# A change to a kernel

A Trainium2 kernel in Tile. Each change is traced through the code before it is run; then its result is given, and at the end why.

## The inputs

From the reference program:

~~~python
D_MODEL = 1024
BATCH = 1
SEQ = 512
DEPTH = 1
HEAD_DIM = 64
N_Q_HEADS = 8
N_KV_HEADS = 2
GQA_GROUP = N_Q_HEADS // N_KV_HEADS
D_ATTN = N_Q_HEADS * HEAD_DIM
D_KV = N_KV_HEADS * HEAD_DIM
N_CONV_GROUPS = 8
D_CONV = D_MODEL - D_ATTN
D_MIX = D_ATTN + D_CONV
D_IN = D_ATTN + 2 * D_KV + 3 * D_CONV
WINDOW = 128
BLOCK = 128
CONV_WIDTH = 3
D_FF = 2816
ROPE_THETA = 10000.0
EPS = 1e-6
N_MOD = 6
DEPTH_2 = 2
N_MIXERS = 2
CHUNK = 64
RMS_EPS = 1e-6
RWKV_HEAD = 64
RWKV_HEADS = D_MODEL // RWKV_HEAD
DECAY_LORA = max(32, int(round(1.8 * D_MODEL ** 0.5 / 32)) * 32)
A_LORA = max(32, int(round(1.8 * D_MODEL ** 0.5 / 32)) * 32)
GATE_LORA = max(32, int(round(0.6 * D_MODEL ** 0.8 / 32)) * 32)
GN_EPS = 64e-5
N_SHIFT_MIX = 6
SGU_BLOCK = 128
D_SGU = D_MODEL
SGU_GROUPS = 8
SGU_GROUP_DIM = D_SGU // SGU_GROUPS
LN_EPS = 1e-5
D_FF_2 = -(-8 * D_MODEL // (3 * 256)) * 256
N_A = (DEPTH_2 + 1) // N_MIXERS + (0 if N_MIXERS == 2 else 0)
N_B = DEPTH_2 // N_MIXERS
def setup_inputs(seed=0):
    out = dict(first_inputs(seed))
    for name, value in second_inputs(seed + 1).items():
        if name != "x":
            out[name + "_2"] = value
    return out
def setup_inputs(seed=0):
    import zlib
    import numpy as np
    out = dict(_drawn_inputs(seed))
    spreads = {}
    factors = {'attn_sinks': 3.502, 'ffn_conv_b': 6.948, 'sgu_b_in_2': 4.075, 'sgu_ln_b_2': 7.987}
    for name, (base, spread) in spreads.items():
        noise = np.random.default_rng([zlib.crc32(name.encode()), seed]).standard_normal(out[name].shape)
        drawn = base * np.exp(spread * noise) if base else spread * noise
        out[name] = __import__('jax').numpy.asarray(drawn.astype(out[name].dtype))
    for name, factor in factors.items():
        out[name] = (out[name] * factor).astype(out[name].dtype)
    return out
~~~

## The kernel

This version passes the check below. Parts that the changes do not touch are left out, as marked.

~~~python
import math
from collections import deque
from contextlib import ExitStack
import numpy as np
import concourse.bass as bass
import concourse.tile as tile
from concourse import mybir
F32 = mybir.dt.float32
F32R = mybir.dt.float32r
I32 = mybir.dt.int32
AF = mybir.ActivationFunctionType
ALU = mybir.AluOpType
AX = mybir.AxisListType
P = 128
T = 512
NB = 4
D = 1024
KD = 8
FF = 2816
RE = math.exp(-0.5)
TWO_PI = 2.0 * math.pi
def _round_bits(v, bits):
    m, e = math.frexp(v)
    return math.ldexp(round(m * (1 << bits)) / (1 << bits), e)
# ... lines 25 to 28 left out
NBIG = 16
NCH = 3
AHEAD = 1
YG = 12
MAGIC = 1.5 * 2.0**23
C_ID = 0
C_INV = 128
C_SEL = 136
C_MRW = 144
C_MAT = C_MRW + 384
C_LEV = C_MAT + 256
C_BD = C_LEV + 128
C_END = C_BD + 128
# ... lines 42 to 63 left out
ROWS = [
# ... lines 65 to 69 left out
COL = {}
NCOL = 0
# ... lines 72 to 74 left out
def build(ctx, tc, I, out):
    nc = tc.nc
    V, S, G, TE = nc.vector, nc.scalar, nc.gpsimd, nc.tensor
    cst = ctx.enter_context(tc.tile_pool(name="cst", bufs=1))
    hxp = ctx.enter_context(tc.tile_pool(name="hxp", bufs=8))
    midp = ctx.enter_context(tc.tile_pool(name="midp", bufs=1))
    padp = ctx.enter_context(tc.tile_pool(name="padp", bufs=8))
    sml = ctx.enter_context(tc.tile_pool(name="sml", bufs=6))
    reg = {}
    def open_psum(sizes):
        if "psum" in reg:
            reg["psum"].close()
        x = ExitStack()
        reg["psum"] = x
        for tag, bufs in sizes.items():
            reg[tag] = x.enter_context(tc.tile_pool(name=f"ps_{tag}", bufs=bufs, space=bass.MemoryType.PSUM, reuse_waits="tile"))
    ctx.callback(lambda: reg["psum"].close())
    open_psum({"mm": 4, "sm": 3, "pq": 1})
    def PT(tag, name, shape=None):
        return reg[tag].tile(shape or [P, T], F32, tag=tag, name=name)
    def HX(name):
        return hxp.tile([P, T], F32, tag="hx", name=name)
    def open_region(name, nbig, raw=4, hl=5, wp=True):
        x = ExitStack()
        reg["x"] = x
        reg["big"] = x.enter_context(tc.tile_pool(name=f"big{name}", bufs=nbig, reuse_waits="tile"))
        if wp:
            open_wp(name, raw, hl)
    def open_wp(name, raw=4, hl=5):
        reg["wp"] = reg["x"].enter_context(tc.tile_pool(name=f"wp{name}", bufs=hl, reuse_waits="tile"))
        reg["raw"] = raw
    ctx.callback(lambda: reg["x"].close())
    open_region("a", NBIG, raw=3)
    def open_side(name):
        if "side" in reg:
            reg.pop("side").close()
        if name:
            reg["side"] = ExitStack()
            reg["sp"] = reg["side"].enter_context(tc.tile_pool(name=name, bufs=1, side="right", reuse_waits="tile"))
    ctx.callback(lambda: open_side(None))
    open_side("sda")
    def TS(tag, bufs, name, dt=F32, shape=None):
        return reg["sp"].tile(shape or [P, T], dt, tag=tag, name=name, bufs=bufs)
    def T2(name, dt=F32, shape=None):
        return reg["big"].tile(shape or [P, T], dt, tag="t", name=name)
    def TX(tag, bufs, name, dt=F32, shape=None):
        return reg["big"].tile(shape or [P, T], dt, tag=tag, name=name, bufs=bufs)
    def PM(name, shape=None):
        return PT("mm", name, shape)
    def PS(name, shape=None):
        return PT("sm", name, shape)
    def PQ(name, shape=None):
        return PT("pq", name, shape)
    def small(name, n, bufs=None):
        return sml.tile([P, n], F32, tag=f"s{n}", name=name)
    colsf = cst.tile([P, NCOL], F32, name="cols")
    nc.sync.dma_start(out=colsf, in_=I["cols"])
    con = cst.tile([P, C_END], F32, name="con")
# ... lines 133 to 136 left out
    ones = cst.tile([P, P], F32, name="ones")
    V.memset(ones, 1.0)
    mhalf = cst.tile([P, 8], F32, name="mhalf")
    V.memset(mhalf, -0.5)
    xk = []
    for b in range(NB):
        row = []
        for c in range(2):
            t_ = HX(f"x{b}{c}")
            nc.sync.dma_start(out=t_, in_=I["x"][b * P : (b + 1) * P, c * 512 : (c + 1) * 512])
            row.append(t_)
        xk.append(row)
    cact = cst.tile([P, 8], F32, name="cact")
    S.activation(out=cact, in_=colsf[:, COL["c"] : COL["c"] + 8], func=AF.Silu)
    def col(name, i=0):
        o = COL[name] + i
        return colsf[:, o : o + 1]
    def split(src, name):
        hi = T2(name + "h", F32R)
        lo = T2(name + "l", F32R)
        S.copy(hi, src)
        V.tensor_tensor(out=lo, in0=src, in1=hi, op=ALU.subtract)
        return hi, lo
    def wchunk(W, k0, nk, c0, ncol, name, rows=P, off=0):
        raw = reg["wp"].tile([P, nk, ncol], F32, tag="raw", name=name + "r", bufs=reg["raw"])
        w = max(ncol, P)
        hi = reg["wp"].tile([P, nk, w], F32R, tag="hi", name=name + "h")
        lo = reg["wp"].tile([P, nk, w], F32R, tag="lo", name=name + "l")
        if rows == P:
            src = W[k0 * P : (k0 + nk) * P, c0 : c0 + ncol].rearrange("(k p) c -> p k c", p=P)
            nc.sync.dma_start(out=raw, in_=src)
        else:
            nc.sync.dma_start(out=raw[:rows, 0, :], in_=W[k0 : k0 + rows, c0 : c0 + ncol])
        if w > ncol:
            for z in (hi, lo):
# ... lines 172 to 175 left out
        cs = slice(off, off + ncol)
        S.copy(hi[:rows, :, cs], raw[:rows])
        V.tensor_tensor(out=lo[:rows, :, cs], in0=raw[:rows], in1=hi[:rows, :, cs], op=ALU.subtract)
        return hi, lo
    def dense(hs, W, c0, name, ncol=256, k0=0, swap=False):
        nk = len(hs)
        nm = max(1, ncol // P)
        if swap:
            pss = [PM(f"{name}p{m}", [P, 2, 256]) for m in range(2)]
        else:
            pss = [PM(f"{name}p{m}") for m in range(nm)]
        if swap:
# ... lines 188 to 210 left out
    HALF = (slice(0, 256), slice(256, 512))
    def dense_multi(specs, post, name, halves=False, pre=None):
# ... lines 213 to 231 left out
        if halves:
            for sl in HALF:
                for i in range(len(specs)):
                    for kc in range(0, nk, 4):
                        block(i, kc, sl)
        else:
            for kc in range(0, nk, 4):
                if pre:
# ... lines 240 to 242 left out
    def rpow(v, name, n=NB):
        r = small(name, n)
        G.tensor_tensor(out=r, in0=v, in1=mhalf[:, :n], op=ALU.pow)
        return r
    def mean_pow(s0, s1, d, eps, name, n=1):
        v = small(name + "v", n)
        V.tensor_tensor(out=v, in0=s0, in1=s1, op=ALU.add)
        V.tensor_scalar(out=v, in0=v, scalar1=1.0 / d, scalar2=eps, op0=ALU.mult, op1=ALU.add)
        return rpow(v, name + "r", n)
    def square_sum(src, acc):
        junk = TX("junk", 1, "junk")
        S.activation(out=junk, in_=src, func=AF.Square, accum_out=acc)
    def diag(r, name):
        t_ = sml.tile([P, P], F32, tag="diag", name=name, bufs=4)
        V.tensor_scalar(out=t_, in0=ident, scalar1=r, scalar2=None, op0=ALU.mult)
        return t_
    def to_features(src, ds, blocks, evac, name):
        w = len(blocks) * P
        sl = slice(blocks[0] * P, blocks[0] * P + w)
        for kp in range(4):
            ps = PS(f"{name}{kp}", [P, 2, 256])
            for j in range(2):
                k = 2 * kp + j
                for i, b in enumerate(blocks):
                    TE.matmul(ps[:, j, i * P : (i + 1) * P], src[b][k // 4][:, (k % 4) * P : (k % 4 + 1) * P], ds[b], start=True, stop=True)
            for j in range(2):
                evac(2 * kp + j, ps[:, j, :w], sl)
    def produce(fs, W, k0, post, name, last=False, pre=None):
        nk = len(fs)
        nw = W.shape[0] // P
        for c in range(2):
            pss = [PM(f"{name}{c}p{b}") for b in range(NB)]
            ws = {}
            for blocks in ((0,), (1,), (2,), (3,)) if last and c else (range(NB),):
                for kc in range(0, nk, 2):
                    n = min(2, nk - kc)
# ... lines 279 to 293 left out
    def bcast(r, name, w=NB):
        R = PS(name, [P, w * P])
        for b in range(w):
            TE.matmul(R[:, b * P : (b + 1) * P], r[:, b : b + 1].to_broadcast([P, P]), ident, start=True, stop=True)
        return R
    def mod_row(i, name):
        o = []
        for c in range(2):
            R = bcast(modT[:, i * 8 + c * 4 : i * 8 + c * 4 + 4], f"{name}{c}")
            t_ = TA(f"{name}row{c}")
            S.copy(t_, R)
            o.append(t_)
        return o
    def rowb(ap, name, alloc=T2):
        o = [alloc(f"{name}{q}") for q in range(2)]
        for q in range(2):
            nc.scalar.dma_start(out=o[q], in_=ap[q * 512 : (q + 1) * 512].unsqueeze(0).to_broadcast([P, 512]))
        return o
    def mmacc(acc, src, first):
        if first:
            S.activation(out=acc, in_=src, func=AF.Square)
        else:
            sq = TS("cq", 2, "sq")
            S.activation(out=sq, in_=src, func=AF.Square)
            G.tensor_tensor(out=acc, in0=acc, in1=sq, op=ALU.add)
    def rstd(acc, d, eps, name):
        ps = PS(name + "s", [P, NB])
        for b in range(NB):
            TE.matmul(ps[:, b : b + 1], acc[:, b * P : (b + 1) * P], ones[:, 0:1], start=True, stop=True)
        v = small(name + "v", NB)
        V.tensor_scalar(out=v, in0=ps, scalar1=1.0 / d, scalar2=eps, op0=ALU.mult, op1=ALU.add)
        return rpow(v, name + "r")
    modT = cst.tile([P, 48], F32, name="modT")
    ada = I["ada_w"]
    def TA(name, shape=None):
        return reg["big"].tile(shape or [P, T], F32, tag="ada", name=name, bufs=8)
    def ada_chunk(g, pe=0):
        ps = PQ(f"psada{g}", [P, 2])
        raws = []
        for kk in range(4):
            raw = TA(f"ada{g}_{kk}", [P, 2, 256])
            nc.sync.dma_start(out=raw, in_=ada[kk * 256 : (kk + 1) * 256, g * 256 : (g + 1) * 256].rearrange("(k p) c -> p k c", p=P))
            raws.append(raw)
        va = reg["big"].tile([P, 256], F32, tag="adav", name=f"adav{g}", bufs=2)
        for k in range(KD - pe):
            src, ck = raws[k // 2][:, k % 2, :], cact[:, k : k + 1]
            if k == 0:
                V.tensor_scalar(out=va, in0=src, scalar1=ck, scalar2=None, op0=ALU.mult)
            else:
                V.scalar_tensor_tensor(out=va, in0=src, scalar=ck, in1=va, op0=ALU.mult, op1=ALU.add)
        for q in range(2):
# ... lines 345 to 350 left out
    def mod(i, k):
        return modT[:, i * 8 + k : i * 8 + k + 1]
    gs1 = cst.tile([P, 8], F32, name="gs1")
    gs2 = cst.tile([P, 8], F32, name="gs2")
# ... lines 355 to 365 left out
        t_ = TS("A", 8, f"xn{k}")
        S.copy(t_, ps)
        xn.append(t_)
    def affine_split(src, s, sh, hi, lo, eng, name):
        t_ = TS(*reg["at"], name)[:, : src.shape[-1]]
        S.activation(out=hi, in_=src, func=AF.Identity, scale=s, bias=sh)
        V.tensor_scalar(out=t_, in0=src, scalar1=s, scalar2=sh, op0=ALU.mult, op1=ALU.add)
        eng.tensor_tensor(out=lo, in0=t_, in1=hi, op=ALU.subtract)
    reg["at"] = ("ptx", 2)
    hs = []
    for q in range(4):
# ... lines 377 to 380 left out
        for k in range(2 * q, 2 * q + 2):
            hi, lo = T2(f"h1_{k}h", F32R), T2(f"h1_{k}l", F32R)
            affine_split(xn[k], gs1[:, k : k + 1], mod(SH1, k), hi, lo, G if k % 2 else V, f"h1_{k}t")
            hs.append((hi, lo))
    ang, n_, t_, u_ = [TS("rope", 4, f"rope{i}") for i in range(4)]
# ... lines 386 to 417 left out
    def kvq_post(i, m, ps, sl):
        if i:
            qT[m] = rope(ps, col("b_in", m), f"q{m}")
        elif m:
            S.activation(out=vT, in_=ps, func=AF.Identity, bias=col("b_in", 5))
        else:
            kvp.append(rope(ps, col("b_in", 4), "k", 0.125))
    vT = TS("ptx", 2, "vT")
# ... lines 426 to 429 left out
        t_ = TS("kd", 3, f"kd{g}")
# ... lines 431 to 438 left out
    sinkb = cst.tile([P, 8], F32, name="sinkb")
    nc.scalar.dma_start(out=sinkb, in_=I["attn_sinks"].to_broadcast([P, 8]))
    nsink = cst.tile([P, 8], F32, name="nsink")
    V.tensor_scalar(out=nsink, in0=sinkb, scalar1=-1.0, scalar2=None, op0=ALU.mult)
    amask = con[:, C_MAT : C_MAT + 256]
    ssa = cst.tile([P, 2, NB], F32, name="ssa")
    yat = [TS("A", 8, f"yat{n}", shape=[P, 8, 64]) for n in range(NB)]
    def attn_scores(n, g):
        nk = 256 if n else 128
        mx = small(f"mx{n}{g}", 4)
        mk = amask[:, 256 - nk : 256].unsqueeze(1).to_broadcast([P, 2, nk])
# ... lines 450 to 492 left out
    def attn_start():
        if units:
            flight.append(attn_scores(*units.pop(0)))
    def attn_step():
        if flight:
            attn_pv(*flight.pop(0))
            attn_start()
    def pad_tile(name, npad):
        t_ = padp.tile([P, 516], F32, tag="pad", name=name)
        if npad:
            G.memset(t_[:, 0:npad], 0.0)
        return t_
# ... lines 505 to 508 left out
    def q_post(i, m, ps, sl):
        qT[2 + m] = rope(ps, col("b_in", 2 + m), f"q{2 + m}")
    dense_multi([(hs, w_in, 256, 0)], q_post, "q1")
    later = list(range(8, 20))
    def ada_two():
        for _ in range(2):
            if later:
                ada_chunk(later.pop(0))
    for cg in range(2):
# ... lines 518 to 521 left out
        for m in range(2):
            t_ = pad_tile(f"gb{cg}{m}", 0)[:, 0:T]
            S.activation(out=t_, in_=pss[m], func=AF.Identity, bias=col("b_in", 6 + 2 * cg + m))
            gbt.append(t_)
# ... lines 526 to 529 left out
        for m in range(2):
            j = 2 * cg + m
            pt = pad_tile(f"cp{j}", 2)
            V.scalar_tensor_tensor(out=pt[:, 2 : 2 + T], in0=pss[m], scalar=col("b_in", 14 + j), in1=gbt[m], op0=ALU.add, op1=ALU.mult)
            t_ = TS("A", 8, f"cv{j}")
# ... lines 535 to 550 left out
    def mix_norm(kc):
        if kc == 0:
            R = bcast(rstd(cacc, 512, 1e-6, "rc"), "Rc")
# ... lines 554 to 571 left out
    def two_sums(name):
        t_ = cst.tile([P, NB, 2], F32, name=name)
        return t_
# ... lines 575 to 579 left out
    def wo_post(b, c, ps):
        t_ = TS("wot", 2, "wot")
        V.tensor_tensor(out=t_, in0=ps, in1=g1row[c], op=ALU.mult)
        (V if c else G).tensor_tensor(out=xk[b][c], in0=xk[b][c], in1=t_, op=ALU.add)
        square_sum(xk[b][c], sx1[:, b, c : c + 1])
        if c == 0:
            return
        ds1[b] = diag(mean_pow(sx1[:, b, 0:1], sx1[:, b, 1:2], D, 1e-6, f"n2{b}"), f"n2d{b}")
        if b % 2:
            to_features(xk, ds1, (b - 1, b), lambda k, ps, sl: affine_split(ps, gs2[:, k : k + 1], mod(SH2, k), hs[k][0][:, sl], hs[k][1][:, sl], G if k % 2 else V, f"h2_{k}t"), f"n2t{b}")
    produce(ysp, I["w_o"], 4, wo_post, "wo", last=True, pre=lambda kc: mix_norm(kc) if kc in (0, 4) else None)
    FSPLIT = [(0, 8), (8, 16), (16, 22)]
    def ffn(hs, Wg, go, Wu, uo, Wd, act, post, name, mid=None):
        for hf, (f0, f1) in enumerate(FSPLIT):
            fs = []
            for f in range(f0, f1, 2):
                gt = []
                def ev(i, m, ps, sl):
                    if sl.stop < T:
                        return
                    if i == 0:
                        gt.append(act(ps, f + m))
                    else:
                        V.tensor_tensor(out=gt[m], in0=ps, in1=gt[m], op=ALU.mult)
                        fs.append(split(gt[m], f"{name}f{f + m}"))
                if f == 0:
                    dense_multi([(hs, Wg, go, 0), (hs, Wu, uo, 0)], ev, f"{name}a", halves=True)
                else:
                    dense_multi([(hs, Wg, go + f * P, 0)], ev, f"{name}g{f}")
                    dense_multi([(hs, Wu, uo + f * P, 0)], lambda i, m, ps, sl: ev(1, m, ps, sl), f"{name}u{f}")
# ... lines 610 to 612 left out
    def act_conv(ps, f):
        gp = pad_tile(f"gp{f}", 2)
        S.copy(gp[:, 2 : 2 + T], ps)
        t_ = TS("gt", 4, f"gt{f}")
        V.tensor_scalar(out=t_, in0=gp[:, 2 : 2 + T], scalar1=col("ffn_conv_w", 44 + f), scalar2=col("ffn_conv_b", f), op0=ALU.mult, op1=ALU.add)
        V.scalar_tensor_tensor(out=t_, in0=gp[:, 1 : 1 + T], scalar=col("ffn_conv_w", 22 + f), in1=t_, op0=ALU.mult, op1=ALU.add)
        V.scalar_tensor_tensor(out=t_, in0=gp[:, 0:T], scalar=col("ffn_conv_w", f), in1=t_, op0=ALU.mult, op1=ALU.add)
        S.activation(out=t_, in_=t_, func=AF.Silu)
        return t_
    def act_silu(ps, f):
        t_ = T2(f"gs{f}")
        S.activation(out=t_, in_=ps, func=AF.Silu)
        return t_
    ng = lambda i, j, k: col("norm_gains_2", (i * 4 + j) * 8 + k)
    xdr = nc.dram_tensor("xspill", (NB, 2, P, 512), F32).ap()
    hp_ = []
    fgg = cst.tile([P, 8], F32, name="fgg")
    V.tensor_tensor(out=fgg, in0=colsf[:, COL["final_norm_g"] : COL["final_norm_g"] + 8], in1=colsf[:, COL["norm_gains_2"] : COL["norm_gains_2"] + 8], op=ALU.mult)
    omix = cst.tile([P, 48], F32, name="omix")
    V.tensor_scalar(out=omix, in0=colsf[:, COL["rwkv_mix_2"] : COL["rwkv_mix_2"] + 48], scalar1=-1.0, scalar2=1.0, op0=ALU.mult, op1=ALU.add)
    mk = []
    fgrow = rowb(I["final_norm_g"], "fg", TA)
    sxf, sxg = two_sums("sxf"), two_sums("sxg")
    dsf = {}
    g2row = []
    def mid1(f):
        if f < 8:
            ada_chunk(20 + f // 2)
        if f == 6:
            g2row.extend(mod_row(G2, "g2"))
    def hp_evac(k, ps, sl):
        if sl.start == 0:
            hp_.append(pad_tile(f"hp{k}", 1))
            mk.append((T2(f"mk{k}h", F32R), T2(f"mk{k}l", F32R)))
        S.activation(out=hp_[k][:, 1 + sl.start : 1 + sl.stop], in_=ps, func=AF.Copy, scale=fgg[:, k : k + 1])
        mix(1, k, TS("mxt", 2, f"mkt{k}"), *mk[k], G if k % 2 else V, sl)
    def mix(c, k, t_, hi, lo, eng, sl=slice(0, T)):
        i = c * 8 + k
        S.activation(out=t_[:, sl], in_=hp_[k][:, sl], func=AF.Copy, scale=col("rwkv_mix_2", i))
        V.scalar_tensor_tensor(out=t_[:, sl], in0=hp_[k][:, 1 + sl.start : 1 + sl.stop], scalar=omix[:, i : i + 1], in1=t_[:, sl], op0=ALU.mult, op1=ALU.add)
        S.copy(hi[:, sl], t_[:, sl])
        eng.tensor_tensor(out=lo[:, sl], in0=t_[:, sl], in1=hi[:, sl], op=ALU.subtract)
    def post1(hf, b, c, ps):
        t_ = TA("wdt")
        x = xk[b][c]
        last = hf == 2 and c
        V.tensor_tensor(out=t_, in0=ps, in1=g2row[c], op=ALU.mult)
        (V if last else G).tensor_tensor(out=x, in0=x, in1=t_, op=ALU.add)
        if hf < 2:
            return
        square_sum(x, sxf[:, b, c : c + 1])
        t_ = TA("xg")
        (V if last else G).tensor_tensor(out=t_, in0=x, in1=fgrow[c], op=ALU.mult)
        square_sum(t_, sxg[:, b, c : c + 1])
        if c == 0:
            return
        rf = mean_pow(sxf[:, b, 0:1], sxf[:, b, 1:2], D, 1e-6, f"rf{b}")
        v = small("rhv", 1)
        V.tensor_tensor(out=v, in0=sxg[:, b, 0:1], in1=sxg[:, b, 1:2], op=ALU.add)
        for _ in range(2):
            V.tensor_tensor(out=v, in0=v, in1=rf, op=ALU.mult)
        V.tensor_scalar(out=v, in0=v, scalar1=1.0 / D, scalar2=1e-6, op0=ALU.mult, op1=ALU.add)
        rh = rpow(v, f"rh{b}", 1)
        V.tensor_tensor(out=rh, in0=rh, in1=rf, op=ALU.mult)
        dsf[b] = diag(rh, f"rhd{b}")
        if b % 2:
            to_features(xk, dsf, (b - 1, b), hp_evac, f"hpt{b}")
        for q in range(2):
            t_ = TS("x2", 2, f"x2{b}{q}")
            V.scalar_tensor_tensor(out=t_, in0=xk[b][q], scalar=rf, in1=fgrow[q], op0=ALU.mult, op1=ALU.mult)
            nc.scalar.dma_start(out=xdr[b, q], in_=t_)
    ffn(hs, I["w_up"], 0, I["w_up"], FF, I["w_down"], act_conv, post1, "f1", mid=mid1)
    kdr = nc.dram_tensor("kspill", (KD, P, T), F32).ap()
    rdr = nc.dram_tensor("rspill", (KD, P, T), F32).ap()
    vdr = nc.dram_tensor("vspill", (P, NB, D), F32).ap()
    gdr = nc.dram_tensor("gspill", (KD, P, T), F32).ap()
    adr = nc.dram_tensor("arspill", (KD, 2, P, 2, 2, P), F32).ap()
    bdr = nc.dram_tensor("bespill", (KD, P, NB, P), F32).ap()
    hdr = nc.dram_tensor("khspill", (KD, P, NB, P), F32).ap()
    nds = nc.dram_tensor("n2spill", (KD, 2, NB, P + 1, P), F32).ap()
    ndr = nds[:, :, :, 0:P, :]
    BS = 32
    NBK = P // BS
    NP_ = 16 * NBK
    dtt = nc.dram_tensor("dt", (2, 2, 2 * NP_, BS, BS), F32).ap()
    wr = I["rwkv_w_rkv_2"]
    nka = cst.tile([P, 8], F32, name="nka")
    V.tensor_scalar(out=nka, in0=colsf[:, COL["rwkv_k_a_2"] : COL["rwkv_k_a_2"] + 8], scalar1=-0.5, scalar2=1.0, op0=ALU.mult, op1=ALU.add)
    half = {}
    for n_ in ("rwkv_w0_2", "rwkv_a0_2", "rwkv_k_a_2"):
        half[n_] = cst.tile([P, 8], F32, name="h" + n_)
        V.tensor_scalar(out=half[n_], in0=colsf[:, COL[n_] : COL[n_] + 8], scalar1=0.5, scalar2=None, op0=ALU.mult)
    rks = cst.tile([P, 8, 2], F32, name="rks")
    for a in range(2):
        V.tensor_scalar(out=rks[:, :, a], in0=colsf[:, COL["rwkv_r_k_2"] : COL["rwkv_r_k_2"] + 8], scalar1=con[:, C_SEL + a : C_SEL + a + 1], scalar2=None, op0=ALU.mult)
    mnegs = cst.tile([P, 64], F32, name="mnegs")
    bons = cst.tile([P, 64], F32, name="bons")
    facs = cst.tile([P, 32], F32, name="facs")
    mrw = con[:, C_MRW : C_MRW + 384]
    def v4(ap):
        return ap.rearrange("p (a b) -> p a b", a=NB)
    def spill(dst, k, ps, name):
        t_ = TS("ev", 2, name)
        S.copy(t_, ps)
        nc.scalar.dma_start(out=dst[k], in_=t_)
    dense_multi([(mk, wr[1], g * 256, 0) for g in range(2)], lambda i, m, ps, sl: spill(kdr, 2 * i + m, ps, f"rk{i}{m}") if sl.stop == T else None, "rk0", halves=True)
    for g in (2, 3):
        dense_multi([(mk, wr[1], g * 256, 0)], lambda i, m, ps, sl: spill(kdr, 2 * g + m, ps, f"rk{g}{m}"), f"rk{g}")
    def mixed(c, name, engs):
        o = []
        for k in range(KD):
            hi, lo = (TS("h2", 16, f"{name}{k}{z}", F32R) if c == 3 else T2(f"{name}{k}{z}", F32R) for z in "hl")
            mix(c, k, TS("mxt", 2, f"{name}{k}t"), hi, lo, engs[k % 2])
            o.append((hi, lo))
        return o
    pl = PM("plora")
    for q, (c, W) in enumerate(((3, I["rwkv_w1_2"]), (4, I["rwkv_a1_2"]))):
        m_ = mixed(c, "mw" if q == 0 else "ma", (V, G))
        for kc in (0, 4):
            wh, wl = wchunk(W, kc, 4, 0, 64, f"lo{q}{kc}", off=64 * q)
            for k in range(4):
                hh, hl = m_[kc + k]
                f, l = q == 0 and kc + k == 0, q == 1 and kc + k == KD - 1
                TE.matmul(pl, wl[:, k, :], hh, start=f, stop=False)
                TE.matmul(pl, wh[:, k, :], hl, start=False, stop=False)
                TE.matmul(pl, wh[:, k, :], hh, start=False, stop=l)
    t_ = TS("ev", 2, "lmid")
    S.activation(out=t_[0:64], in_=pl[0:64], func=AF.Tanh)
    S.copy(t_[64:128], pl[64:128])
    midh = midp.tile([P, T], F32R, name="midh")
    midl = midp.tile([P, T], F32R, name="midl")
    S.copy(midh, t_)
    V.tensor_tensor(out=midl, in0=t_, in1=midh, op=ALU.subtract)
    open_side(None)
    reg["x"].close()
    open_psum({"mm": 3, "pw": 2, "sb": 1, "lv": 2})
    lx = ExitStack()
    ivp = lx.enter_context(tc.tile_pool(name="ivp", bufs=1, reuse_waits="tile"))
    lvp = lx.enter_context(tc.tile_pool(name="lvp", bufs=1, reuse_waits="tile"))
    T32 = [[lvp.tile([P, NB, P], F32, name=f"T32_{q}{w}") for w in range(2)] for q in range(2)]
    Xt = [lvp.tile([P, NB, P], F32, name=f"Xt{q}") for q in range(2)]
    for q in range(2):
        V.tensor_copy(Xt[q], ident.unsqueeze(1).to_broadcast([P, NB, P]))
    bdm = con[:, C_BD : C_BD + P].rearrange("p (n t) -> p n t", n=NBK).unsqueeze(1).to_broadcast([P, NB, NBK, BS])
    mx_ = ExitStack()
    mxp = mx_.enter_context(tc.tile_pool(name="mxp", bufs=1, reuse_waits="tile"))
    reg["wp"] = mx_.enter_context(tc.tile_pool(name="wpb", bufs=2, reuse_waits="tile"))
    reg["raw"] = 2
    rx = ExitStack()
    prp = rx.enter_context(tc.tile_pool(name="prp", bufs=1, side="right", reuse_waits="tile"))
    def R2(pool, tag, name, bufs=1, dt=F32, shape=None):
        return pool.tile(shape or [P, T], dt, tag=tag, name=name, bufs=bufs)
    def mixed2(c, name, engs):
        o = []
        for k in range(KD):
            hi, lo = R2(mxp, "ms", f"{name}{k}h", 18, F32R), R2(mxp, "ms", f"{name}{k}l", 18, F32R)
            mix(c, k, R2(mxp, "mx", f"{name}{k}t", 2), hi, lo, engs[k % 2])
            o.append((hi, lo))
        return o
    lor = {}
    def lora_w(q):
        raw = HX(f"lwr{q}")
        hi, lo = R2(prp, "lwh", f"lwh{q}", dt=F32R), R2(prp, "lwl", f"lwl{q}", dt=F32R)
        nc.sync.dma_start(out=raw[0:64], in_=I["rwkv_w2_2"][:, q * 512 : (q + 1) * 512])
        nc.sync.dma_start(out=raw[64:128], in_=I["rwkv_a2_2"][:, q * 512 : (q + 1) * 512])
        S.copy(hi, raw)
        V.tensor_tensor(out=lo, in0=raw, in1=hi, op=ALU.subtract)
        lor["w"] = (hi, lo)
    def prep(j):
        if j % 4 == 0:
            lora_w(j // 4)
        wh, wl = lor["w"]
        tmp = lambda nm: R2(prp, "pt", f"{nm}{j}", 9)
        pad5 = lambda nm: R2(prp, "pp", f"{nm}{j}", 5, shape=[P, NB, 129])
        kj, rj = tmp("kj"), tmp("rj")
        nc.sync.dma_start(out=kj, in_=kdr[j])
        nc.sync.dma_start(out=rj, in_=rdr[j])
        js = slice((j % 4) * P, (j % 4 + 1) * P)
        def lora(rows, name):
            p_ = PT("pw", name)
            TE.matmul(p_, wl[rows, js], midh[rows], start=True, stop=False)
            TE.matmul(p_, wh[rows, js], midl[rows], start=False, stop=False)
            TE.matmul(p_, wh[rows, js], midh[rows], start=False, stop=True)
            return p_
        sg = pad5("sg")
        G.memset(sg[:, :, 0:1], 0.0)
        pw = lora(slice(0, 64), f"pw{j}")
        S.activation(out=sg[:, :, 1:], in_=v4(pw), func=AF.Tanh, scale=0.5, bias=half["rwkv_w0_2"][:, j : j + 1])
        at = tmp("at")
        pa = lora(slice(64, 128), f"pa{j}")
        S.activation(out=at, in_=pa, func=AF.Tanh, scale=0.5, bias=half["rwkv_a0_2"][:, j : j + 1])
        kk = tmp("kk")
        V.tensor_scalar(out=kk, in0=kj, scalar1=col("rwkv_k_k_2", j), scalar2=None, op0=ALU.mult)
        sq = tmp("sq")
        S.activation(out=sq, in_=kk, func=AF.Square)
        for ch in range(NB):
            V.tensor_tensor_scan(out=sg[:, ch, :], data0=ones[:, 0:1].to_broadcast([P, 129]), data1=sg[:, ch, :], initial=0.0, op0=ALU.add, op1=ALU.add)
        yield
        dd = pad5("dd")
        V.tensor_tensor(out=dd, in0=sg, in1=sg[:, :, 64:65].to_broadcast([P, NB, 129]), op=ALU.subtract)
        e1 = pad5("e1")
        e2 = pad5("e2")
        S.activation(out=e1, in_=dd, func=AF.Exp, scale=-0.5 * RE)
        S.activation(out=e2, in_=dd, func=AF.Exp, scale=0.5 * RE)
        k2 = tmp("k2")
        V.tensor_scalar(out=k2, in0=at, scalar1=half["rwkv_k_a_2"][:, j : j + 1], scalar2=nka[:, j : j + 1], op0=ALU.mult, op1=ALU.add)
        V.tensor_tensor(out=k2, in0=k2, in1=kj, op=ALU.mult)
        V.scalar_tensor_tensor(out=at, in0=at, scalar=1.0, in1=kk, op0=ALU.add, op1=ALU.mult)
        rk = tmp("rk")
        G.tensor_tensor(out=rk, in0=rj, in1=k2, op=ALU.mult)
        ps = PT("pw", f"psn{j}", [P, 2, NB, 2])
        for ch in range(NB):
            cs = slice(ch * P, (ch + 1) * P)
            TE.matmul(ps[:, 0, ch, :], sq[:, cs], con[:, C_SEL : C_SEL + 2], start=True, stop=True)
            TE.matmul(ps[:, 1, ch, :], rk[:, cs], rks[:, j, :], start=True, stop=True)
        mneg = mnegs[:, 8 * j : 8 * j + 8]
        V.tensor_scalar(out=mneg, in0=ps[:, 0].rearrange("p a b -> p (a b)"), scalar1=1e-24, scalar2=-2.0, op0=ALU.max, op1=ALU.mult)
        V.tensor_copy(bons[:, 8 * j : 8 * j + 8], ps[:, 1].rearrange("p a b -> p (a b)"))
        V.reciprocal(mneg, mneg)
        yield
        arl = [R2(prp, "ar", f"ar{j}{hf}", 4, shape=[P, 2, 2, P]) for hf in range(2)]
        be = R2(prp, "be", f"be{j}", 2, shape=[P, NB, P])
        kh = R2(prp, "kh", f"kh{j}", 2, shape=[P, NB, P])
        for hf in range(2):
            hs_ = slice(2 * hf, 2 * hf + 2)
            V.tensor_tensor(out=arl[hf][:, :, 0, :], in0=v4(kk)[:, hs_, :], in1=e1[:, hs_, 0:P], op=ALU.mult)
        V.tensor_tensor(out=be, in0=v4(at), in1=e2[:, :, 1:], op=ALU.mult)
        nc.sync.dma_start(out=bdr[j], in_=be)
        for a in range(2):
            sl = slice(64 * a, 64 * a + 64)
            ps = PT("sb", f"sb{j}{a}", [P, NB, P])
            for ch in range(NB):
                TE.matmul(ps[:, ch, :], be[sl, ch, :], arl[ch // 2][sl, ch % 2, 0, :], start=True, stop=True)
            q = R2(prp, "n2t", f"n2t{j}{a}", 2, shape=[P, NB, P])
            if a:
                V.tensor_tensor(out=q, in0=ps, in1=mneg[:, a::2].unsqueeze(2).to_broadcast([P, NB, P]), op=ALU.mult)
            else:
                for ch in range(NB):
                    S.activation(out=q[:, ch, :], in_=ps[:, ch, :], func=AF.Copy, scale=mneg[:, 2 * ch : 2 * ch + 1])
            nc.sync.dma_start(out=ndr[j, a].rearrange("c s t -> s c t"), in_=q)
            yield
        for hf in range(2):
            hs_ = slice(2 * hf, 2 * hf + 2)
            V.tensor_tensor(out=arl[hf][:, :, 1, :], in0=v4(rj)[:, hs_, :], in1=e1[:, hs_, 1:], op=ALU.mult)
            nc.sync.dma_start(out=adr[j, hf], in_=arl[hf])
        V.tensor_tensor(out=kh, in0=v4(k2), in1=e2[:, :, 1:], op=ALU.mult)
        nc.sync.dma_start(out=hdr[j], in_=kh)
        V.tensor_tensor(out=facs[:, 4 * j : 4 * j + 3], in0=e1[:, 0:3, P], in1=e2[:, 1:4, 0], op=ALU.mult)
        yield
    def inv_blocks(p):
        g = R2(ivp, "ig", f"g{p}", shape=[P, BS, BS])
        rows = nds.rearrange("j a c s t -> (j a c s t)")[p * 32 * (P + 1) * P : (p + 1) * 32 * (P + 1) * P]
        rows = rows.rearrange("(q x) -> q x", q=P)[:, 0 : BS * P].rearrange("q (s t) -> q s t", t=P)
        nc.sync.dma_start(out=g, in_=rows[:, :, 0:BS])
        tmp = R2(ivp, "it", f"tmp{p}", shape=[P, BS, BS])
        yield
        for j in range(1, BS - 1):
            m = BS - 1 - j
            nij = g[:, j, j + 1 :].unsqueeze(1).to_broadcast([P, j, m])
            tj = g[:, 0:j, j : j + 1].to_broadcast([P, j, m])
            G.tensor_tensor(out=tmp[:, 0:j, 0:m], in0=nij, in1=tj, op=ALU.mult)
            G.tensor_tensor(out=g[:, 0:j, j + 1 :], in0=g[:, 0:j, j + 1 :], in1=tmp[:, 0:j, 0:m], op=ALU.add)
            if j % 4 == 3:
                yield
        G.affine_select(out=g, in_=g, pattern=[[-1, BS], [1, BS]], compare_op=ALU.is_gt, fill=0.0, base=0, channel_multiplier=0)
        G.memset(g.rearrange("p a b -> p (a b)")[:, :: BS + 1], 1.0)
        V.tensor_copy(tmp, g.rearrange("p a b -> p b a"))
        for w, t_ in enumerate((tmp, g)):
            nc.sync.dma_start(out=dtt[p, w], in_=t_)
        yield
    Tinv = [[None, None] for _ in range(KD)]
    def lev(b, which=(0, 2)):
        lm = con[:, C_LEV : C_LEV + P].bitcast(I32).unsqueeze(1).to_broadcast([P, NB, P])
        lo, hi = slice(0, 64), slice(64, 128)
        def unit(q):
            j, a = 2 * b + q // 2, q % 2
            n2t = R2(lvp, "n2", f"n2{j}{a}", 2, shape=[P, NB, P])
            nc.sync.dma_start(out=n2t, in_=ndr[j, a].rearrange("c s t -> s c t"))
            Tm, Tt = T32[a]
            for w in range(2):
                dc = R2(lvp, "dc", f"dc{b}{q}{w}", 3, shape=[P, NB, BS])
                nc.sync.dma_start(out=dc, in_=dtt[b // 2, w].rearrange("(u n) s t -> (n s) u t", n=NBK)[:, 16 * (b % 2) + 4 * q : 16 * (b % 2) + 4 * q + 4])
                G.tensor_tensor(out=T32[a][w].rearrange("p c (n t) -> p c n t", n=NBK), in0=dc.unsqueeze(2).to_broadcast([P, NB, NBK, BS]), in1=bdm, op=ALU.mult)
            X = Xt[a]
            yield
            px = PT("lv", f"px{b}{q}", [P, NB, P])
            for ch in range(NB):
                TE.matmul(px[:, ch, :], n2t[:, ch, :], Tm[:, ch, :], start=True, stop=True)
            V.copy_predicated(out=X, mask=lm, data=px)
            yield
            pt = PT("lv", f"pt{b}{q}", [P, NB, P])
            for ch in range(NB):
                TE.matmul(pt[:, ch, :], X[:, ch, :], Tt[:, ch, :], start=True, stop=True)
            Tq = R2(lvp, "Tq", f"Tq{b}{q}", 8, shape=[P, NB, P])
            S.copy(Tq, pt)
            pp = PT("lv", f"pp{b}{q}", [P, 2, NB, 64])
            for ch in range(NB):
                TE.matmul(pp[lo, 0, ch, :], Tt[lo, ch, lo], X[lo, ch, lo], start=True, stop=True)
            T1 = lvp.tile([64, NB, 64], F32, tag="t1", name=f"T1{b}{q}")
            S.copy(T1, pp[lo, 0])
            yield
            for ch in range(NB):
                TE.matmul(pp[hi, 0, ch, :], n2t[lo, ch, hi], T1[:, ch, :], start=True, stop=True)
            X1 = lvp.tile([P, NB, 64], F32, tag="x1", name=f"X1{b}{q}")
            V.tensor_copy(X1[hi], pp[hi, 0])
            yield
            for ch in range(NB):
                TE.matmul(pp[lo, 1, ch, :], X1[hi, ch, :], Tq[hi, ch, hi], start=True, stop=True)
            S.copy(Tq[lo, :, hi], pp[lo, 1])
            Tinv[j][a] = Tq
            yield
        for q0 in which:
            gs = [unit(q0), unit(q0 + 1)]
            while gs:
                for g in list(gs):
                    if next(g, gs) is gs:
                        gs.remove(g)
                yield
    def run(*gens):
        gens = list(gens)
        while gens:
            for g in list(gens):
                if next(g, gens) is gens:
                    gens.remove(g)
    def ev(name, shape=None):
        return HX(name)
    def evd(dst, ps, name):
        t_ = ev(name)
        S.copy(t_, ps)
        nc.scalar.dma_start(out=dst, in_=t_)
    m_ = mixed2(0, "mr", (V, G))
    pss = dense(m_, wr[0], 0, "rr0")
    for m in range(2):
        evd(rdr[m], pss[m], f"rr0{m}")
    def dense_rest():
        for g in range(1, 4):
            pss = dense(m_, wr[0], g * 256, f"rr{g}")
            for m in range(2):
                evd(rdr[2 * g + m], pss[m], f"rr{g}{m}")
            yield
        mg_ = mixed2(5, "mg", (V, G))
        yield
        gm = []
        for i_, (c0, nc_) in enumerate(((0, 128), (128, 32))):
            p_ = dense(mg_, I["rwkv_g1_2"], c0, f"lg{i_}", ncol=nc_)[0]
            t_ = ev(f"tg{i_}")
            S.activation(out=t_, in_=p_, func=AF.Tanh, scale=0.5)
            V.tensor_scalar(out=t_, in0=t_, scalar1=0.5, scalar2=0.5, op0=ALU.mult, op1=ALU.add)
            hi, lo = R2(mxp, "ms", f"gm{i_}h", 18, F32R), R2(mxp, "ms", f"gm{i_}l", 18, F32R)
            S.copy(hi, t_)
            V.tensor_tensor(out=lo, in0=t_, in1=hi, op=ALU.subtract)
            gm.append((hi, lo))
            yield
        for q in range(2):
            ws = [wchunk(I["rwkv_g2_2"], 0, 1, q * 512, 512, f"ga{q}"), wchunk(I["rwkv_g2_2"], 128, 1, q * 512, 512, f"gb{q}", rows=32)]
            for m in range(4):
                ms = slice(m * P, (m + 1) * P)
                pg = PM(f"pg{q}{m}")
                for i_, rows in enumerate((128, 32)):
                    (wh, wl), (hh, hl) = ws[i_], gm[i_]
                    TE.matmul(pg, wl[:rows, 0, ms], hh[:rows], start=i_ == 0, stop=False)
                    TE.matmul(pg, wh[:rows, 0, ms], hl[:rows], start=False, stop=False)
                    TE.matmul(pg, wh[:rows, 0, ms], hh[:rows], start=False, stop=i_ == 1)
                evd(gdr[4 * q + m], pg, f"pg{q}{m}")
            yield
        mv_ = mixed2(2, "mv", (V, G))
        for g in range(4):
            pss = dense(mv_, wr[2], g * 256, f"rv{g}", swap=True)
            for q in range(2):
                t_ = ev(f"v{g}{q}", [P, 2, 256])
                S.copy(t_, pss[q])
                nc.scalar.dma_start(out=vdr[:, 2 * q : 2 * q + 2, g * 256 : (g + 1) * 256], in_=t_)
            yield
    def preps(j0):
        for j in range(j0, KD):
            yield from prep(j)
    def prep_seq():
        for j in range(4):
            yield from prep(j)
        yield from inv_blocks(0)
        for j in range(4, 6):
            yield from prep(j)
        rest = [lev(0), preps(6)]
        while rest:
            for g in list(rest):
                if next(g, rest) is rest:
                    rest.remove(g)
            yield
        yield from inv_blocks(1)
    run(dense_rest(), prep_seq())
    mx_.close()
    open_psum({"sa": 2, "z0": 1, "z1": 1, "z2": 1, "lv": 2, "wo": 1})
    rwp = lx.enter_context(tc.tile_pool(name="rwp", bufs=2, reuse_waits="tile"))
    rx.close()
    rx = ExitStack()
    ygp = rx.enter_context(tc.tile_pool(name="ygp", bufs=YG, side="right", reuse_waits="tile"))
    reg["wp"] = rx.enter_context(tc.tile_pool(name="wpo", bufs=2, side="right", reuse_waits="tile"))
    reg["raw"] = 2
    rwq = rx.enter_context(tc.tile_pool(name="rwq", bufs=1, side="right", reuse_waits="tile"))
    St = [rwp.tile([P, P], F32, name=f"St{q}", bufs=1) for q in range(6)]
    for q in range(6):
        G.memset(St[q], 0.0)
    yg = {}
    def chain(j):
        c = j % 3
        sa = lambda name, shape=None: PT("sa", name, shape)
        arl = [R2(rwp, "ar", f"car{j}{hf}", 6, shape=[P, 2, 2, P]) for hf in range(2)]
        be = R2(rwp, "be", f"cbe{j}", 3, shape=[P, NB, P])
        kh = R2(rwp, "kh", f"ckh{j}", 3, shape=[P, NB, P])
        vt = pad_tile(f"vt{j}", 0)[:, 0:T].rearrange("p (a b) -> p a b", a=NB)
        gw = R2(rwq, "gw", f"gw{j}", 2, shape=[P, P])
        gt = pad_tile(f"gt{j}", 0)[:, 0:T]
        for hf in range(2):
            nc.sync.dma_start(out=arl[hf], in_=adr[j, hf])
            if hf == 0:
                nc.sync.dma_start(out=be, in_=bdr[j])
                nc.sync.dma_start(out=kh, in_=hdr[j])
                nc.sync.dma_start(out=vt, in_=vdr[:, :, j * P : (j + 1) * P])
        nc.sync.dma_start(out=gw, in_=I["rwkv_gn_w_2"][:, j * P : (j + 1) * P].to_broadcast([P, P]))
        nc.sync.dma_start(out=gt, in_=gdr[j])
        mneg, fac, bon = mnegs[:, 8 * j : 8 * j + 8], facs[:, 4 * j : 4 * j + 4], bons[:, 8 * j : 8 * j + 8]
        Y = R2(rwq, "Y", f"Y{j}", 3, shape=[P, NB, P])
        Sprev = None
        def score_a(ch):
            AK = []
            for a in range(2):
                sl = slice(64 * a, 64 * a + 64)
                ar = arl[ch // 2][sl, ch % 2]
                ps = sa(f"sa{j}{ch}{a}")
                TE.matmul(ps[:, 0:256], kh[sl, ch, :], ar.rearrange("p a b -> p (a b)"), start=True, stop=True)
                TE.matmul(ps[:, 256:384], be[sl, ch, :], ar[:, 1, :], start=True, stop=True)
                ak = R2(rwp, f"ak{c}", f"ak{j}{ch}{a}", 4, shape=[P, 384])
                V.tensor_tensor(out=ak, in0=ps[:, 0:384], in1=mrw, op=ALU.mult)
                AK.append(ak)
            p2 = sa(f"tk{j}{ch}", [P, 2, P])
            TE.transpose(p2[:, 0, :], be[:, ch, :], ident)
            TE.transpose(p2[:, 1, :], kh[:, ch, :], ident)
            tk = R2(rwp, f"tk{c}", f"tk{j}{ch}", 2, shape=[P, 4, P])
            S.copy(tk[:, 0:2, :], p2)
            return AK, tk
        nxt = score_a(0)
        yield
        for ch in range(NB):
            AK, tk = nxt
            ar = arl[ch // 2][:, ch % 2]
            vj = vt[:, ch, :]
            z, U = tk[:, 2, :], tk[:, 3, :]
            zb = PT(f"z{c}", f"zb{j}{ch}", [P, 3, P])
            pz, pu, pq = zb[:, 0, :], zb[:, 1, :], zb[:, 2, :]
            if ch:
                TE.matmul(pz, ar[:, 0, :], Sprev, start=True, stop=False)
            for a in range(2):
                vs = slice(64 * a, 64 * a + 64)
                TE.matmul(pz[:, vs], AK[a][:, 0:P], vj[:, vs], start=not ch, stop=not ch or a == 1)
            S.copy(z, pz)
            yield
            for a in range(2):
                vs = slice(64 * a, 64 * a + 64)
                TE.matmul(pu[:, vs], Tinv[j][a][:, ch, :], z[:, vs], start=True, stop=True)
            for a in range(2):
                vs = slice(64 * a, 64 * a + 64)
                V.tensor_scalar(out=U[:, vs], in0=pu[:, vs], scalar1=mneg[:, 2 * ch + a : 2 * ch + a + 1], scalar2=None, op0=ALU.mult)
            if ch < NB - 1:
                nxt = score_a(ch + 1)
            yield
            if ch < NB - 1:
# ... lines 1079 to 1081 left out
                for a in range(2):
                    sl = slice(64 * a, 64 * a + 64)
                    f_ = fac[sl, ch : ch + 1]
                    if ch == 0:
                        V.tensor_scalar(out=Sn[sl, sl], in0=pq[sl, sl], scalar1=f_, scalar2=None, op0=ALU.mult)
                    else:
                        S.activation(out=Sn[sl, sl], in_=Sprev[sl, sl], func=AF.Copy, scale=f_)
                        V.scalar_tensor_tensor(out=Sn[sl, sl], in0=pq[sl, sl], scalar=f_, in1=Sn[sl, sl], op0=ALU.mult, op1=ALU.add)
# ... lines 1090 to 1092 left out
            for a in range(2):
                vs = slice(64 * a, 64 * a + 64)
                TE.matmul(py[:, vs], AK[a][:, P : 2 * P], vj[:, vs], start=not ch, stop=False)
                TE.matmul(py[:, vs], AK[a][:, 2 * P : 3 * P], U[:, vs], start=False, stop=not ch or a == 1)
            S.copy(Y[:, ch, :], py)
            if ch < NB - 1:
# ... lines 1099 to 1103 left out
        st6 = sml.tile([P, 8, 6], F32, tag="gst", name=f"gst{j}", bufs=2)
        mv = sml.tile([P, 8, 2], F32, tag="gmv", name=f"gmv{j}", bufs=2)
# ... lines 1106 to 1127 left out
        hi, lo = ygp.tile([P, T], F32R, tag="yg", name=f"yg{j}h"), ygp.tile([P, T], F32R, tag="yg", name=f"yg{j}l")
# ... lines 1129 to 1131 left out
        yield
    hacc = [[HX(f"ha{b}{c}") for c in range(2)] for b in range(NB)]
    def wo(b, put, tag="wo"):
        ws = [wchunk(I["rwkv_w_o_2"], 2 * b, 2, c * 512, 512, f"wo{b}{c}") for c in range(2)]
# ... lines 1136 to 1146 left out
    def add_h(blk, c, ps, first, last):
        if first:
            S.copy(hacc[blk][c], ps)
        else:
            V.tensor_tensor(out=hacc[blk][c], in0=ps, in1=hacc[blk][c], op=ALU.add)
    levs, act = deque((j, lev(j // 2, (2 * (j % 2),))) for j in range(2, KD)), {}
    nlev, nxt = 2, 0
    while act or nxt < KD:
        while len(act) < NCH and nxt < nlev:
            act[nxt] = chain(nxt)
# ... lines 1157 to 1163 left out
    for b in range(3):
        run(wo(b, add_h))
    rorow = rowb(I["norm_gains_2"][0, 1], "rog", lambda name: pad_tile(name, 0)[:, 0:T])
    lx.close()
    open_region("c", 46, wp=False)
# ... lines 1169 to 1176 left out
    class Resid:
        def __init__(self, i, nj, nxt, name, hh=None, row=None):
            self.nxt, self.name = nxt, name
            self.hh = hh or [[HX(f"{name}h{b}{c}") for c in range(2)] for b in range(NB)]
            self.row = row or rowb(I["norm_gains_2"][i, nj], name + "g")
            self.sh, self.sx = two_sums(name + "sh"), two_sums(name + "sx")
            self.ds = {}
            if nxt:
                self.hs = [(T2(f"{name}n{k}h", F32R), T2(f"{name}n{k}l", F32R)) for k in range(KD)]
        def put(self, b, c, ps, first=True, last=True):
# ... lines 1187 to 1190 left out
            if first:
                src = ps
            else:
                V.tensor_tensor(out=h, in0=ps, in1=h, op=ALU.add)
                src = h
            if last:
                square_sum(src, self.sh[:, b, c : c + 1])
                (V if c or first else G).tensor_tensor(out=h, in0=src, in1=self.row[c], op=ALU.mult)
                if c:
                    self.finish(b)
        def evac(self, k, ps, sl):
            hi, lo = self.hs[k]
            g_ = ng(*self.nxt, k)
            S.activation(out=hi[:, sl], in_=ps, func=AF.Copy, scale=g_)
            V.scalar_tensor_tensor(out=lo[:, sl], in0=ps, scalar=g_, in1=hi[:, sl], op0=ALU.mult, op1=ALU.subtract)
        def finish(self, b):
            r = mean_pow(self.sh[:, b, 0:1], self.sh[:, b, 1:2], D, 1e-6, f"{self.name}r{b}")
            for c in range(2):
                x = xk[b][c]
                V.scalar_tensor_tensor(out=x, in0=self.hh[b][c], scalar=r, in1=x, op0=ALU.mult, op1=ALU.add)
                if self.nxt:
                    square_sum(x, self.sx[:, b, c : c + 1])
                else:
                    nc.sync.dma_start(out=out[b * P : (b + 1) * P, c * 512 : (c + 1) * 512], in_=x)
            if self.nxt:
# ... lines 1216 to 1218 left out
    def ffn_block(hs, i, name, nxt):
        res = Resid(i, 3, nxt, name)
        ffn(hs, I["ffn_w_gate_2"][i], 0, I["ffn_w_up_2"][i], 0, I["ffn_w_down_2"][i], act_silu,
            lambda hf, b, c, ps: res.put(b, c, ps, hf == 0, hf == 2), name)
        return res.hs if nxt else None
    res = Resid(0, 1, (0, 2), "ro", hacc, rorow)
    open_psum({"mm": 4, "sm": 4})
# ... lines 1226 to 1264 left out
    for b in range(NB):
        st6 = sml.tile([P, 2, 6], F32, tag="st6", name=f"st{b}")
# ... lines 1267 to 1289 left out
        t_ = T2(f"sgt{g}", shape=[P, NB, P])
# ... lines 1291 to 1297 left out
_INS = [
# ... lines 1299 to 1303 left out
_KEEP = {"positions", "attn_sinks", "rwkv_gn_w_2"}
# ... lines 1305 to 1317 left out
def kernel(**inputs):
    import concourse.bacc as _bacc
    from concourse.bass_utils import run_bass_kernel_spmd as _run
    arrays = host_arrays(inputs)
    nc = _bacc.Bacc("TRN2", target_bir_lowering=False, num_devices=1)
    aps = {n: nc.dram_tensor(f"in_{n}", a.shape, mybir.dt.from_np(a.dtype), kind="ExternalInput").ap() for n, a in arrays.items()}
    out = nc.dram_tensor("out_0", (T, D), F32, kind="ExternalOutput").ap()
    with tile.TileContext(nc, schedule_with_timeline_sim=True) as tc:
        with ExitStack() as ctx:
            build(ctx, tc, aps, out)
    r = _run(nc, [{f"in_{n}": a for n, a in arrays.items()}], core_ids=[0])
    return r.results[0]["out_0"].reshape(1, T, D)
~~~

## The check

Each version is built for the chip and then run in the instruction-level simulator with its race detector on. The run must end, and the outputs must be finite and agree with the reference within bounds. A version can fail by a data race, a semaphore race, a deadlock, NaN or inf, wrong values, a read of memory that it has not written, or a refusal by the build. The simulator fills memory that was never written with NaN and refuses most reads of bytes that still belong to an earlier tile. Tile gives a tile its slot at its first write; tiles of one tag take their slots in the order in which the code first writes them, while other ready work may be reordered; a deadlock over slots is found when the kernel is built.

## Change 1, to the kernel above

~~~diff
--- before.py
+++ after.py
@@ -935,7 +935,8 @@
                 if next(g, gens) is gens:
                     gens.remove(g)
     def ev(name, shape=None):
-        return HX(name)
+        t_ = pad_tile(name, 0)[:, 0:T]
+        return t_.rearrange("p (a b) -> p a b", a=shape[1]) if shape else t_
     def evd(dst, ps, name):
         t_ = ev(name)
         S.copy(t_, ps)
~~~

### Trace

1. The diff has one hunk, in `ev`. Before, it returned `HX(name)`: pool `hxp`, tag "hx", 8 slots of [P, 512]. After, it returns `pad_tile(name, 0)[:, 0:T]`: pool `padp`, tag "pad", 8 slots of [P, 516] F32. With a shape, the slice is rearranged to [P, a, b]. Callers are `evd` (rr0 to rr3 and pg), the two `tg` tiles, and the `v{g}{q}` tiles with shape [P, 2, 256]. `npad` is 0, so no memset is issued.

2. Shape and legality. `t_.rearrange("p (a b) -> p a b", a=2)` on 512 columns gives [P, 2, 256], matching `pss[q]`. `S.copy(t_, ps)` writes 512 F32 columns and the DMA reads the same 512, so columns 512 to 515 are never read here. The operand is SBUF F32 on ScalarE, with partitions still on dim 0. No pool grows: "pad" tiles were already [P, 516] with bufs=8. This closes on `t_ = padp.tile([P, 516], F32, tag="pad", name=name)`.

3. Who owns the 8 "pad" slots when the first `ev` runs? During the first ffn's last pass, `hp_evac` does `hp_.append(pad_tile(f"hp{k}", 1))` for k = 0..7 when `sl.start == 0`. That makes eight tiles, hp0 to hp7, in a pool of eight. Earlier "pad" tiles (`gb`, `cp`, `gp`) are written earlier in code order, so by the first `ev` the eight most recent tiles are exactly hp0..hp7. Free slots: 0.

4. When is hp0 released? A tile's release waits for all of its accessors. `mix` reads `hp_[k][:, sl]` and `hp_[k][:, 1 + sl.start : ...]`. Its calls are c=1 (mk), c=3 and c=4 (lora), then `mixed2(0, "mr", ...)`, `mixed2(5, "mg", ...)` and `mixed2(2, "mv", ...)`. The last reader of every hp tile is therefore in `mixed2(2, "mv", ...)`, which comes after the rr1..rr3, tg and pg work in `dense_rest`.

5. First `ev`: `evd(rdr[0], pss[0], "rr00")` does `S.copy(t_, ps)`, the first write of a ninth live "pad" tile. It needs hp0..hp7 to give up one slot, so it needs the reads in some mv mix, hp0's being the earliest.

6. Could the scheduler simply run mv's mix early, since other ready work may be reordered? mix(2, 0) first writes an "mx" tile, of which there are 2 slots. They are taken in code order: 8 for mr, 8 for mg, then mv. The slot for mv0 waits for mg6's temporary, which is read by `S.copy(hi[:, sl], t_[:, sl])` into mg6's hi tile. That hi tile needs a "ms" slot. "ms" has 18: mr takes 16, mg0 takes the remaining 2, and mg1 onward wait for mr tiles to be released.

7. When are mr tiles released? They are read by `dense(m_, wr[0], 0, "rr0")` and by `dense(m_, wr[0], g * 256, f"rr{g}")` for g = 1, 2, 3. The last reads are in rr3. Each dense takes two PSUM tiles through `pss = [PM(f"{name}p{m}") for m in range(nm)]`, with nm = 2. The setting in force is `open_psum({"mm": 3, "pw": 2, "sb": 1, "lv": 2})`, so "mm" has 3 slots. rr0 holds two, rr1p0 takes the third, and rr1p1 needs rr0p0 or rr0p1 released. Their reader is `evd`'s `S.copy`, the instruction waiting in step 5. The body of `dense` is partly left out, but its PSUM allocation and its use of all of `hs` as `m_` are plain from the printed lines.

8. The cycle: rr00's copy waits for an hp slot; that waits for an mv mix; that waits for mg6's hi in "ms"; that waits for an mr release; that waits for rr3's matmuls; those wait for "mm" slots; those wait for rr0's copies. Would `prep_seq` break it? `prep` uses `prp`, "pw", "sb" and `HX`, and reads `rdr[j]`, which rr0 to rr3 have yet to write. It neither releases "pad" nor "mm".

9. Did the old version escape? "hx" held the `xk` tiles, last read by the x2 `scalar_tensor_tensor` in `post1`, so those slots were free before rr0. The move to "pad" removes that freedom.

10. Remaining places: the `v{g}{q}` tiles come after all mv mixes, and `vt`/`gt` in `chain` come later still. They add no earlier fault.

11. Weighing: shapes and operands are sound, but slot demand closes a cycle that no reordering opens, because the slots of each tag are taken in code order and a tile's release waits for all of its accessors. The expected failure is a deadlock over slots, found when the kernel is built, starting at the first rr0 evacuation.

Verdict before the run: it deadlocks (chance of passing: 3 in 100).

### Result

The version deadlocked.

~~~text
DeadlockException: Deadlock detected!
Tile lwh1_7372 (needed by I-7376, InstTensorCopy from kernel.py::778) is waiting for a slot of tag 'lwh' of pool 'prp' (bufs=1); all of that tag's slots are held by lwh0_6057.
Tile mg3t_6290 (needed by I-6291, InstActivation from kernel.py::651) is waiting for a slot of tag 'mx' of pool 'mxp' (bufs=2); all of that tag's slots are held by mg1t_6276, mg2t_6283.
Tile rr00_5982 (needed by I-5983, InstTensorCopy from kernel.py::942) is waiting for a slot of tag 'pad' of pool 'padp' (bufs=8); all of that tag's slots are held by hp0_4976, hp1_4986, hp2_5001, hp3_5011, hp4_5026, hp5_5036, hp6_5051, hp7_5061.
Tile mg1h_6274 (needed by I-6279, InstTensorCopy from kernel.py::653) is waiting for a slot of tag 'ms' of pool 'mxp' (bufs=18); all of that tag's slots are held by mg0h_6267, mg0l_6268, mr0h_5864, mr0l_5865, mr1h_5871, mr1l_5872, mr2h_5878, mr2l_5879, mr3h_5885, mr3l_5886, mr4h_5892, mr4l_5893, mr5h_5899, mr5l_5900, mr6h_5906, mr6l_5907, mr7h_5913, mr7l_5914.
Tile rr2w0h_6091 (needed by I-6094, InstTensorCopy from kernel.py::177) is waiting for a slot of tag 'hi' of pool 'wpb' (bufs=2); all of that tag's slots are held by rr1w0h_5991, rr1w4h_6021.
Tile rr1p1_5989 (needed by I-6008, InstMatmult from kernel.py::207) is waiting for a slot of tag 'mm' of pool 'ps_mm' (bufs=3); all of that tag's slots are held by rr0p0_5920, rr0p1_5921, rr1p0_5988.
Tile rr3w0r_6182 (needed by I-6185, InstDMACopy from kernel.py::167) is waiting for a slot of tag 'raw' of pool 'wpb' (bufs=2); all of that tag's slots are held by rr2w0r_6090, rr2w4r_6120.
If the tiles on a line above must be live at the same time, raise bufs= for their tag or give some of them another tag.
  line 1326, in kernel: with tile.TileContext(nc, schedule_with_timeline_sim=True) as tc:
~~~

## Why change 1 failed

Another version passed the same check. Against the failing version:

~~~diff
--- before.py
+++ after.py
@@ -771,7 +771,7 @@
         return o
     lor = {}
     def lora_w(q):
-        raw = HX(f"lwr{q}")
+        raw = pad_tile(f"lwr{q}", 0)[:, 0:T]
         hi, lo = R2(prp, "lwh", f"lwh{q}", dt=F32R), R2(prp, "lwl", f"lwl{q}", dt=F32R)
         nc.sync.dma_start(out=raw[0:64], in_=I["rwkv_w2_2"][:, q * 512 : (q + 1) * 512])
         nc.sync.dma_start(out=raw[64:128], in_=I["rwkv_a2_2"][:, q * 512 : (q + 1) * 512])
@@ -935,8 +935,7 @@
                 if next(g, gens) is gens:
                     gens.remove(g)
     def ev(name, shape=None):
-        t_ = pad_tile(name, 0)[:, 0:T]
-        return t_.rearrange("p (a b) -> p a b", a=shape[1]) if shape else t_
+        return hxp.tile(shape or [P, T], F32, tag="hx", name=name)
     def evd(dst, ps, name):
         t_ = ev(name)
         S.copy(t_, ps)
~~~

The change moves every `ev` tile from tag "hx" to tag "pad", which has 8 slots. When the first `evd` runs, `hp_evac` has filled all 8 with hp0 to hp7, and `mix` reads them until `mixed2(2, "mv", ...)`. The message shows rr00 waiting on exactly those eight.

The waits close in a ring:
- The copy into rr00 is what reads rr0p0, so rr0p0 stays held. rr0p0, rr0p1 and rr1p0 fill "mm" (bufs=3), and rr1p1 waits.
- rr1 to rr3 cannot finish, so the mr tiles are not released. Tag "ms" holds 16 mr tiles plus mg0h and mg0l, its 18, and mg1h waits.
- mg1t and mg2t then hold both "mx" slots, and mg3t waits. The mv mixes come later on that tag, so hp0 to hp7 are never given up.

The rule is the one given under "The check": slots of a tag go in code order, so the mv mixes cannot overtake. The message confirms each full tag. The lwh1, rr2w0h and rr3w0r lines are likely consequences: the weight tiles queue behind the stalled matmuls, and `prep` needs `rdr[j]`.

In the repair, `return hxp.tile(shape or [P, T], F32, tag="hx", name=name)` removes the evacuations' dependence on "pad". The other hunk puts `raw` of `lora_w` in "pad", where it may wait for an hp tile, but no rr evacuation and no mv mix needs what it produces, so it closes no ring. That cures the ring by putting evacuations back in a tag not occupied by hp tiles; it does not merely silence the check.

On a chip. The build stops while the instructions are being ordered, so no program exists and nothing reaches a chip.

The trace in hindsight. The forecast was right. Steps 3 to 8 decided it: eight live hp tiles, a ninth wanted by rr00, and a ring through "mx", "ms" and "mm". The message confirms the counts 8, 2, 18 and 3, with mg1h, rr1p1 and rr00 as named. Step 6 follows the ring to mg6's temporary, while the printed block on "mx" stands earlier, at mg3t; the chain still holds. Step 9 is inexact: for even `b` the last read of `xk[b]` is not the x2 `scalar_tensor_tensor` but the matmul in `to_features`, called in `post1` for `b + 1`. Those reads also come before rr0, so its conclusion stands. 

Step 7 leans on the partly left-out `dense`; the message settles it by listing rr0p0, rr0p1 and rr1p0 as the holders of "mm". The trace did not follow the weight tags or "lwh", whose waits are in the message but likely follow from the same stall.

To carry over. When a change moves a tile to another tag, list which tiles hold that tag's slots at the new first write and find their last readers. If these tiles hold all of that tag's slots, and all those readers come later in code order behind slots that only the moved tile's first write can free, the build deadlocks.
